# A change to a kernel

A Trainium2 kernel in raw Bass. Each change is traced through the code before it is run; then its result is given, and at the end why.

## The inputs

From the reference program:

~~~python
D_MODEL = 1024
BATCH = 1
SEQ = 256
DEPTH = 2
ATTN_HEADS = 8
ATTN_KV_HEADS = 2
ATTN_HEAD_DIM = D_MODEL // ATTN_HEADS
ATTN_WIDTH = ATTN_HEADS * ATTN_HEAD_DIM
ATTN_KV_WIDTH = ATTN_KV_HEADS * ATTN_HEAD_DIM
ATTN_ROT_DIM = ATTN_HEAD_DIM // 4
IDX_HEADS = 8
IDX_DIM = 64
IDX_ROT_DIM = IDX_DIM // 4
INDEX_TOPK = 256
Q_BLOCK = 128
ROPE_THETA = 500000.0
GDN_HEADS = 8
GDN_DK = 128
GDN_DV = 128
GDN_QK_WIDTH = GDN_HEADS * GDN_DK
GDN_WIDTH = GDN_HEADS * GDN_DV
GDN_QKV_WIDTH = 2 * GDN_QK_WIDTH + GDN_WIDTH
CONV_K = 4
CHUNK = 64
N_BRANCH = 2
NORM_EPS = 1e-6
IN_SPLITS = [
    ATTN_WIDTH,
    ATTN_KV_WIDTH,
    ATTN_KV_WIDTH,
    ATTN_WIDTH,
    IDX_HEADS * IDX_DIM,
    IDX_DIM,
    IDX_HEADS,
    GDN_QKV_WIDTH,
    GDN_WIDTH,
    GDN_HEADS,
    GDN_HEADS,
    N_BRANCH * D_MODEL,
]
IN_COLS = sum(IN_SPLITS)
IN_SPLIT_IDX = [sum(IN_SPLITS[:i + 1]) for i in range(len(IN_SPLITS) - 1)]
N_MIXERS = 4
HEADS_PER_GROUP = 4
NSA_HEADS = HEADS_PER_GROUP
def setup_inputs(seed=0):
    out = dict(first_inputs(seed))
    for name, value in second_inputs(seed + 1).items():
        if name != "x":
            out[name + "_2"] = value
    return out
def setup_inputs(seed=0):
    import zlib
    import numpy as np
    out = dict(_drawn_inputs(seed))
    spreads = {}
    factors = {'gdn_norm_gain': 2.714,
     'nsa_qk_gain_2': 4.113,
     'diff_qk_gain_2': 3.167,
     'gla_norm_2': 3.37,
     'hgrn_norm_2': 3.337,
     'ple_norm_2': 38.636,
     'diff_lambda_2': 4.219,
     'diff_norm_2': 5.619,
     'norm_ffn_2': 3.002}
    for name, (base, spread) in spreads.items():
        noise = np.random.default_rng([zlib.crc32(name.encode()), seed]).standard_normal(out[name].shape)
        drawn = base * np.exp(spread * noise) if base else spread * noise
        out[name] = __import__('jax').numpy.asarray(drawn.astype(out[name].dtype))
    for name, factor in factors.items():
        out[name] = (out[name] * factor).astype(out[name].dtype)
    return out
~~~

## The kernel

This version passes the check below. Parts that the changes do not touch are left out, as marked.

~~~python
import math
from contextlib import ExitStack
import numpy as np
import concourse.bass as bass
from concourse import mybir
P = 128
S = 256
T = S // P
D = 1024
KD = D // P
DEPTH = 2
F32 = mybir.dt.float32
# ... lines 13 to 18 left out
NONCAUSAL = -3.0e38
# ... lines 20 to 27 left out
HD = 64
# ... lines 29 to 31 left out
FF = 3584
NE = 8
PLE = 256
# ... lines 35 to 41 stand in the diff
        sems = {}
        def sem(name):
            if name not in sems:
                sems[name] = ctx.enter_context(nc.semaphore(name))
            return sems[name]
# ... lines 47 to 68 left out
        X = x_t[:, :].rearrange("p (t d) -> p t d", t=T)
        ht_t = sb("hT", KD * S)
        HT = ht_t[:, :].rearrange("p (k s) -> p k s", k=KD)
# ... lines 72 to 75 left out
        ring = sb("ring", RING * HALF)
        ident_t = sb("ident", P)
        IDENT = ident_t[:, :]
# ... lines 79 to 86 left out
        iota_t = sb("iota", P)
# ... lines 88 to 98 left out
        GAINC = cols_t[:, 0:64]
        TAPS = cols_t[:, 64:256].rearrange("p (l k c) -> p l k c", l=DEPTH, k=CONV)
        rows_t = sb("param_rows", 2440)
        at = [0]
# ... lines 103 to 138 left out
        def view(a, n):
            assert a + n <= AREA
            return area[:, a:a + n]
        psum = ctx.enter_context(nc.psum_tensor("psum", [P, 8, 512], F32))
        PS = psum[:, :, :]
        def banks(a, n):
            return PS[:, a:a + n, :].rearrange("p b c -> p (b c)")
# ... lines 146 to 149 left out
            def do(self, ins):
                self.n += 1
                ins.then_inc(self.own, 1)
                self.eng.wait_ge(self.own, self.n)
            def after(self, ins, name):
                told[name] = told.get(name, 0) + 1
                self.eng.wait_ge(signal(name), reached(name, told[name]))
            def fence(self):
                self.fences += 1
                self.eng.drain().then_inc(sem("fence"), 1)
                self.eng.wait_ge(sem("fence"), 4 * self.fences)
        WOVEN = ("p1", "zb", "gate")
# ... lines 162 to 168 stand in the diff
        def tile(group, w, c0, n, evac, nk=KD):
            per = nk if nk * n <= HALF else nk // 2
            first = len(LOADS)
            for k in range(0, nk, per):
                LOADS.append(((per, n), [(None, kview(w)[:, k:k + per, c0:c0 + n])]))
            bank = 0 if group[0] in WOVEN else 2 * (len(TILES) % 2)
            TILES.append(dict(group=group, n=n, c0=c0, evac=evac, first=first, halves=nk // per, per=per, nk=nk,
                              end=len(LOADS), bank=bank))
        def span(group, w, c0, c1, evac, nk=KD):
# ... lines 178 to 189 left out
        for L in range(DEPTH):
            span(("u", L), A["w_in_2"][L], 0, COLS2, "act")
            CMPW[L] = len(LOADS)
            for q in range(4):
                src = A["nsa_cmp_w1_2"][L].rearrange("j (l d) n -> j d l n", d=HD)
                LOADS.append(((8, 256), [(j, src[j, :, 8 * q:8 * q + 8, :]) for j in range(2)]))
            span(("out2", L), A["w_out_2"][L], 0, D, "dve")
            if L % 2 == 0:
                for c in range(0, FF, 512):
                    tile(("ffn", L), A["ffn_w_gate_2"][0], c, 512, "act")
                    tile(("ffn", L), A["ffn_w_up_2"][0], c, 512, "dve")
                DOWN[L] = len(LOADS)
                for k in range(0, FF // P, 2):
# ... lines 203 to 217 stand in the diff
            kind = TILES[g]["evac"]
            return "gemm_out_" + kind, sum(1 for d in TILES[:g + 1] if d["evac"] == kind)
# ... lines 220 to 226 stand in the diff
            before = [b for b in range(g) if TILES[b]["bank"] == TILES[g]["bank"]]
            if before:
                name, value = evacuated(before[-1])
                pe.wait_ge(sem(name), value)
        def gemm_steps(pe, gs, lhs, whole=None):
            for g in gs:
                d = TILES[g]
                gemm_begin(pe, g)
                for h in range(d["halves"]):
# ... lines 236 to 240 left out
                    for k in range(d["per"]):
# ... lines 242 to 245 left out
                        if (k + 1) % max(1, d["per"] // 4) == 0:
                            if k == d["per"] - 1:
                                last.then_inc(sem("weights_used"), 1)
# ... lines 249 to 275 left out
        def transposes(blocks, bank0):
            for b, block in enumerate(blocks):
                for t in range(T):
                    src = block(t)
# ... lines 280 to 283 left out
        def bc(ap, shape):
            return ap.to_broadcast(shape)
        def norm_act(s, n):
# ... lines 287 to 292 left out
            s.after(nc.scalar.activation(XN[:, 1, :], X[:, 1, :], ACT.Square, accum_out=SS[:, 1:2]).then_inc(sem("norm_sums"), 1), "norm_sums")
            s.eng.wait_ge(sem("norm_means"), n + 1)
            s.after(nc.scalar.activation(RT, MSQ, ACT.Sqrt).then_inc(sem("norm_roots"), 1), "norm_roots")
        def norm_dve(s, n, gain):
            s.eng.wait_ge(sem("norm_sums"), n + 1)
            s.after(nc.vector.tensor_scalar(MSQ, SS, 1.0 / D, EPS, ALU.mult, ALU.add).then_inc(sem("norm_means"), 1), "norm_means")
# ... lines 299 to 318 left out
        U = view(0, T * (QKV0)).rearrange("p (t c) -> p t c", t=T)
# ... lines 320 to 351 left out
                            last.then_inc(sem("weights_used"), 1)
# ... lines 353 to 358 left out
        def proj1_act(s, L):
# ... lines 360 to 371 left out
            for j, g in enumerate(group("qkv", L)):
                s.eng.wait_ge(sem("weights_used"), used(TILES[g]["end"] - 1))
                src = acc(g).rearrange("p b (j s) -> p (b j) s", j=2)
# ... lines 375 to 390 left out
                s.eng.wait_ge(sem("weights_used"), used(TILES[g]["end"] - 1))
# ... lines 392 to 395 left out
        SG = [xn_t[:, 1024 * i:1024 * i + 1024].rearrange("p (t c) -> p t c", t=T) for i in range(2)]
        def woven_act(s, names, L):
            for name in names:
                for i, g in enumerate(group(name, L)):
# ... lines 400 to 402 left out
                    s.eng.wait_ge(sem("weights_used"), used(d["end"] - 1))
                    a, b = d["c0"], d["c0"] + d["n"]
                    if name == "p1":
                        parts = [(U[:, :, max(a, lo):min(b, hi)], max(a, lo), min(b, hi), f) for lo, hi, f in
                                 ((0, Z0, ACT.Copy), (Z0, QI0, ACT.Silu), (QI0, QKV0, ACT.Copy))
                                 if max(a, lo) < min(b, hi)]
                    elif name == "zb":
                        parts = [(P1B[:, :, a - ZB0:b - ZB0], a, b, ACT.Silu)]
                    else:
                        if i >= 2:
                            s.eng.wait_ge(sem("gated"), 4 * L + i - 1)
                        parts = [(SG[i % 2], a, b, ACT.Sigmoid)]
                    for dst, lo, hi, f in parts[:-1]:
                        s.do(nc.scalar.activation(dst, acc(g)[:, :, lo - a:hi - a], f))
                    dst, lo, hi, f = parts[-1]
# ... lines 418 to 489 left out
        def gdn_pe(pe, L):
# ... lines 491 to 498 left out
            for c in range(2):
# ... lines 500 to 517 left out
                for lv in range(1, LEVELS):
                    base = ((2 * L + c) * (LEVELS - 1) + lv - 1) * 2
# ... lines 520 to 633 left out
        def gdn_pool(s, L):
            for c in range(2):
                for lv in range(1, LEVELS):
                    for u in range(2):
                        base = ((2 * L + c) * (LEVELS - 1) + lv - 1) * 2
# ... lines 639 to 841 left out
        def rope(s, v, half, f0, tmp):
# ... lines 843 to 847 left out
            for t in range(T):
                at, bt, ct, st, u, w = a[:, t], b[:, t], cos[:, t], sin[:, t], t1[:, t], t2[:, t]
# ... lines 850 to 911 left out
        def dsa_pool(s, L):
            for t in range(T):
                s.eng.wait_ge(sem("dsa_index"), 2 * L + t + 1)
                v = ISC[:, 0:(t + 1) * P]
                s.after(nc.gpsimd.affine_select(out=v, in_=v, compare_op=ALU.is_ge, fill=NONCAUSAL, base=t * P,
                                                pattern=[[-1, (t + 1) * P]], channel_multiplier=1)
# ... lines 918 to 985 left out
                s.eng.wait_ge(sem("weights_used"), used(d["end"] - 1))
# ... lines 987 to 1022 left out
                s.eng.wait_ge(sem("weights_used"), used(d["end"] - 1))
                s.after(nc.scalar.activation(U2[:, :, d["c0"]:d["c0"] + d["n"]], acc(g)[:, :, 0:d["n"]], ACT.Copy).then_inc(sem("gemm_out_act"), 1), "gemm_out_act")
# ... lines 1025 to 1064 left out
                last.then_inc(sem("weights_used"), 1)
# ... lines 1066 to 1134 left out
            s.eng.wait_ge(sem("weights_used"), used(CMPW[L] + 3))
# ... lines 1136 to 1177 left out
        def prep_dve(s, L):
# ... lines 1179 to 1189 left out
            for i, (c, g) in enumerate(((KS0, 6), (KW0, 8))):
                src = bc(U2[:, :, c:c + HD].unsqueeze(2), [P, T, 2, HD])
# ... lines 1192 to 1323 left out
        def gla_pe(pe, L):
# ... lines 1325 to 1329 left out
            def out(u):
# ... lines 1331 to 1335 left out
                dst = PS[:, 3, (4 * t + h) * HD:(4 * t + h + 1) * HD]
# ... lines 1337 to 1457 left out
        def post_dve(s, L):
# ... lines 1459 to 1473 left out
            s.after(nc.vector.tensor_tensor(MIX[:, :, 768:D], MIX[:, :, 768:D], U2[:, :, ROG0:ROG0 + 256], ALU.mult).then_inc(sem("mix_ready"), 1), "mix_ready")
# ... lines 1475 to 1477 left out
        def ffn_pe(pe, L):
            gs = group("ffn", L)
            def turn(f):
                pe.wait_ge(sem("gemm_out_dve"), evacuated(gs[2 * f + 1])[1])
                if f >= 2:
                    pe.wait_ge(sem("ffn_HT"), f - 1)
                transposes([(lambda t, j=j: HTOK[f % 2][:, t, j * P:(j + 1) * P]) for j in range(4)], 4 + 2 * (f % 2))\
                    .then_inc(sem("ffn_T"), 1)
# ... lines 1486 to 1492 left out
            for i in range(14):
# ... lines 1494 to 1502 left out
                last.then_inc(sem("weights_used"), 1)
        def ffn_act(s, L):
            gs = group("ffn", L)
            def back(f):
                s.eng.wait_ge(sem("ffn_T"), f + 1)
                b = 4 + 2 * (f % 2)
                s.after(nc.scalar.activation(HFT[:, 4 * f:4 * f + 4, :], banks(b, 2).rearrange("p (k s) -> p k s", k=4),
                                            ACT.Copy).then_inc(sem("ffn_HT"), 1), "ffn_HT")
            for f in range(7):
                s.eng.wait_ge(sem("weights_used"), used(TILES[gs[2 * f]]["end"] - 1))
                if f >= 2:
                    s.eng.wait_ge(sem("gemm_out_dve"), evacuated(gs[2 * f - 3])[1])
                s.after(nc.scalar.activation(SGF[f % 2], acc(gs[2 * f]), ACT.Silu).then_inc(sem("gemm_out_act"), 1), "gemm_out_act")
# ... lines 1516 to 1519 left out
        def ffn_dve(s, L):
            gs = group("ffn", L)
            for f in range(7):
                g = gs[2 * f + 1]
                s.eng.wait_ge(sem("weights_used"), used(TILES[g]["end"] - 1))
# ... lines 1525 to 1528 left out
            s.eng.wait_ge(sem("weights_used"), used(DOWN[L] + 13))
            s.after(nc.vector.tensor_tensor(x_t[:, :], x_t[:, :], banks(0, 4), ALU.add).then_inc(sem("x_updated"), 1), "x_updated")
# ... lines 1531 to 1542 left out
        def ple_act(s, L):
            s.eng.wait_ge(sem("ple_T"), L + 1)
            s.after(nc.scalar.activation(PPT, PS[:, 4, :].rearrange("p (k s) -> p k s", k=2), ACT.Copy).then_inc(sem("ple_pT"), 1), "ple_pT")
            for g in group("pg", L):
                d = TILES[g]
                s.eng.wait_ge(sem("weights_used"), used(d["end"] - 1))
                s.after(nc.scalar.activation(SGP[:, :, d["c0"]:d["c0"] + 512], acc(g), ACT.Sigmoid).then_inc(sem("gemm_out_act"), 1), "gemm_out_act")
        def ple_dve(s, L):
            s.eng.wait_ge(sem("gemm_out_act"), evacuated(group("pg", L)[-1])[1])
            for g in group("pp", L):
                d = TILES[g]
                c = slice(d["c0"], d["c0"] + 512)
                s.eng.wait_ge(sem("weights_used"), used(d["end"] - 1))
# ... lines 1556 to 1600 stand in the diff
            for t in range(T):
                for k in range(KD):
                    last = nc.tensor.matmul(PS[:, 4, t * NE:(t + 1) * NE], ht_lhs(k, t), ROUTER[:, k, :],
                                            start=k == 0, stop=k == KD - 1)
# ... lines 1605 to 1607 left out
            nc.tensor.matmul(PS[:, 5, NE:2 * NE], ONES, MASK[:, 0, :], start=True, stop=False)
            nc.tensor.matmul(PS[:, 5, NE:2 * NE], SUPPER, MASK[:, 1, :], start=False, stop=True)
            nc.tensor.matmul(PS[:, 5, 2 * NE:3 * NE], ONES, MASK[:, 0, :], start=True, stop=False)
# ... lines 1611 to 1617 stand in the diff
                s.do(nc.vector.max(TOP[:, t, :], LOGX[:, t, 0:NE]))
            s.do(nc.vector.tensor_copy(RPL[:, :, 0:2], TOP[:, :, 0:2]))
            for t in range(T):
                s.do(nc.vector.match_replace(out=LW[:, t, 0:14], in_to_replace=RPL[:, t, :],
                                             in_values=LOGX[:, t, 0:14], imm_value=TAKEN))
            s.after(nc.vector.tensor_scalar(MASK, LW[:, :, 0:NE], TAKEN, None, ALU.is_equal).then_inc(sem("moe_mask"), 1), "moe_mask")
            s.after(nc.vector.tensor_tensor(EXPL, LOGX[:, :, 0:NE], bc(TOP[:, :, 0:1], [P, T, NE]), ALU.subtract).then_inc(sem("moe_shifted"), 1), "moe_shifted")
# ... lines 1625 to 1631 left out
                                                ALU.add, ALU.mult))
            s.do(nc.vector.tensor_scalar(SLOT, SLOT, -1.0, None, ALU.add))
            s.do(nc.vector.tensor_reduce(CNT, PS[:, 5, 2 * NE:3 * NE], AX.X, ALU.max))
# ... lines 1635 to 1786 stand in the diff
        def rows_of(a):
            return a.rearrange("a b -> (a b)") if len(a.shape) == 2 else a.rearrange("a b c -> (a b c)")
        PARAMS = [(R_GDN, A["gdn_norm_gain"]), (R_KI, A["idx_k_gain"]), (R_DT, A["dt_bias"]), (R_EA, A["a_log"]),
# ... lines 1790 to 1809 left out
        def load_params(eng, a, b):
            for dst, src in OTHERS[a:b]:
                eng.dma_start(dst, src, allow_slow_non_contiguous=True).then_inc(sem("params"), 16)
        N_COLS, N_PARAMS = 4 + DEPTH, len(OTHERS)
        assert N_PARAMS <= 32
        def setup_pool(s):
            g = nc.gpsimd
            def triangle(dst, fill_where_not, base, step, cm, op=ALU.is_ge):
                s.do(g.affine_select(out=dst, in_=dst, compare_op=op, fill=fill_where_not, base=base,
                                     pattern=step, channel_multiplier=cm))
            s.do(g.memset(IDENT, 0.0))
            s.after(g.affine_select(out=IDENT, in_=IDENT, compare_op=ALU.not_equal, fill=1.0, base=0,
                                   pattern=[[-1, P]], channel_multiplier=1).then_inc(sem("ident_ready"), 1), "ident_ready")
# ... lines 1823 to 1847 left out
            for t in range(T):
                s.do(g.memset(CB[:, t, :], 0.0))
                triangle(CB[:, t, :], NEG, t * P, [[-1, S]], 1)
                s.do(g.memset(COK[:, t, :], 1.0))
# ... lines 1852 to 1858 stand in the diff
            pe.wait_ge(sem("col_params"), 16 * N_COLS)
            nc.tensor.transpose(PS[:, 0, 0:64], PSTAGE[0:64, 0, :], IDENT[0:64, 0:64])
            for L in range(DEPTH):
# ... lines 1862 to 1867 left out
        def setup_dve(s):
            s.eng.wait_ge(sem("params"), 16 * N_PARAMS)
            s.eng.wait_ge(sem("consts_ready"), 1)
            for L in range(DEPTH):
# ... lines 1872 to 1874 left out
                s.after(nc.vector.tensor_reduce(LAMS, LAMP.rearrange("p (a d) -> p a d", a=2), AX.X, ALU.add).then_inc(sem("lam_sum"), 1), "lam_sum")
# ... lines 1876 to 1905 left out
        def _(sp):
            sp.dma_start(X, A["x"].rearrange("b (t p) d -> p (b t) d", p=P)).then_inc(sem("x_loaded"), 16)
# ... lines 1908 to 1926 stand in the diff
        @block.gpsimd
        def _(pool):
# ... lines 1929 to 1937 left out
            pool.dma_start(RFINAL, A["final_gain"].partition_broadcast(P)).then_inc(sem("final_gain"), 16)
# ... lines 1939 to 1949 left out
        def _(act):
# ... lines 1951 to 1967 left out
            for L in range(DEPTH):
# ... lines 1969 to 1981 left out
                    ffn_act(s, L)
                else:
# ... lines 1984 to 1990 stand in the diff
                ple_act(s, L)
                s.fence()
        @block.vector
        def _(dve):
# ... lines 1995 to 2013 left out
            s.after(nc.vector.tensor_tensor(X, XN, bc(RFINAL.unsqueeze(1), [P, T, D]), ALU.mult).then_inc(sem("x_updated"), 1), "x_updated")
            s.fence()
            for L in range(DEPTH):
# ... lines 2017 to 2029 left out
                else:
                    route_dve(s)
# ... lines 2032 to 2039 stand in the diff
                    s.after(nc.vector.tensor_copy(SS[:, 0:1], SS[:, 0:1]).then_inc(sem("x_updated"), 1), "x_updated")
                s.fence()
                norm_dve(s, n, GAINC[:, 48 + 8 * L:56 + 8 * L])
# ... lines 2043 to 2047 left out
        def _(pe):
# ... lines 2049 to 2067 left out
            for L in range(DEPTH):
# ... lines 2069 to 2083 left out
                s.fence()
                if L % 2 == 0:
                    ffn_pe(pe, L)
# ... lines 2087 to 2093 stand in the diff
                ht += 1
                pe.wait_ge(sem("ht_ready"), 2 * ht - 1)
                ple_pe(pe, L, 2 * ht)
# ... lines 2097 to 2104 left out
OVER = 128
# ... lines 2106 to 2118 left out
~~~

## The check

Each version is built for the chip and then run in the instruction-level simulator with its race detector on. The run must end, and the outputs must be finite and agree with the reference within bounds. A version can fail by a data race, a semaphore race, a deadlock, NaN or inf, wrong values, a read of memory that it has not written, or a refusal by the build. The simulator fills memory that was never written with NaN and refuses most reads of bytes that still belong to an earlier tile.

## Change 1, to the kernel above

~~~diff
--- before.py
+++ after.py
@@ -35,7 +35,14 @@
 LEVELS = 7
 RING = 7
 HALF = 2048
-PER_EXPERT = 2 * 7 * 2 + 14
+PIECE = 448
+GROUP = 2 * PIECE
+MOE_RING = 8
+MOE_SLOT = 4 * PIECE
+DOWN_SLOTS = 16
+PER_EXPERT = 4 * 8 + DOWN_SLOTS
+CAP = 96
+BLOCKS = CAP // 32
 def blocks_kernel(nc, A, out):
     ctx = ExitStack()
     with ctx:
@@ -162,7 +169,7 @@
         TILES, LOADS = [], []
         def half_view(n, shape):
             k, w = shape
-            r = n % RING
+            r = slot_of(n)
             return ring[:, r * HALF:r * HALF + k * w].rearrange("p (k w) -> p k w", k=k)
         def kview(w):
             return w.rearrange("(k p) n -> p k n", p=P)
@@ -203,15 +210,27 @@
                     LOADS.append(((2, D), [(None, kview(A["ffn_w_down_2"][0])[:, k:k + 2, :])]))
             else:
                 MOE0 = len(LOADS)
+                MOE1 = MOE0 + NE * PER_EXPERT
                 for _ in range(NE * PER_EXPERT):
                     LOADS.append(None)
             span(("pg", L), A["ple_w_gate_2"][L], 0, D, "act")
             span(("pp", L), A["ple_w_proj_2"][L], 0, D, "dve", PLE // P)
+        def slot_of(n):
+            return (n - MOE1 if n >= MOE1 else n - MOE0) % RING
         LANDED, counts = [], [0] * RING
         for n, load in enumerate(LOADS):
-            counts[n % RING] += 16 * (len(load[1]) if load else 1)
-            LANDED.append(counts[n % RING])
-        assert PER_EXPERT % RING == 0
+            if load:
+                counts[slot_of(n)] += 16 * len(load[1])
+            LANDED.append(counts[slot_of(n)])
+        assert PER_EXPERT % MOE_RING == 0 and RING * HALF == MOE_RING * MOE_SLOT
+        def freed_before(n):
+            if MOE0 <= n < MOE0 + MOE_RING:
+                return MOE0 - RING + ((n - MOE0 + 1) * MOE_SLOT - 1) // HALF + 1
+            if MOE1 <= n < MOE1 + RING:
+                return MOE1 - MOE_RING + ((n - MOE1 + 1) * HALF - 1) // MOE_SLOT + 1
+            if MOE0 <= n < MOE1:
+                return n - MOE_RING + 1
+            return n - RING + 1
         def group(name, L):
             return [g for g, d in enumerate(TILES) if d["group"] == (name, L)]
         def evacuated(g):
@@ -220,7 +239,7 @@
         def acc(g):
             return PS[:, TILES[g]["bank"]:TILES[g]["bank"] + 2, :]
         def landed(eng, n):
-            eng.wait_ge(sem(f"landed{n % RING}"), LANDED[n])
+            eng.wait_ge(sem(f"landed{slot_of(n)}"), LANDED[n])
         def used(n):
             return n + 1
         def gemm_begin(pe, g):
@@ -1556,45 +1575,60 @@
                 s.after(nc.vector.tensor_tensor(TMP, SGP[:, :, c], acc(g), ALU.mult).then_inc(sem("gemm_out_dve"), 1), "gemm_out_dve")
                 s.do(nc.vector.tensor_tensor(X[:, :, c], X[:, :, c], TMP, ALU.add))
             s.after(nc.vector.tensor_copy(SS[:, 0:1], SS[:, 0:1]).then_inc(sem("x_updated"), 1), "x_updated")
-        SLOTS = 128
-        PALL = view(0, T * NE * SLOTS).rearrange("p (t e s) -> p t e s", t=T, e=NE)
-        WSEL = view(2048, T * NE * SLOTS).rearrange("p (t e s) -> p t e s", t=T, e=NE)
-        PWT = view(4096, NE * S).rearrange("p (e s) -> p e s", e=NE)
-        PWE = view(6144, S)
-        XG = view(6400, KD * SLOTS).rearrange("p (k s) -> p k s", k=KD)
-        HET = view(7424, (FF // P) * SLOTS).rearrange("p (k s) -> p k s", s=SLOTS)
-        SGE = [view(11008 + 512 * i, 512) for i in range(2)]
-        HE = [view(12032 + 512 * i, 512) for i in range(2)]
-        YE = view(13056, D)
-        LOGX = view(14080, T * 16).rearrange("p (t e) -> p t e", t=T)
-        LW = view(14112, T * 16).rearrange("p (t e) -> p t e", t=T)
-        RPL, TOP = view(14144, 16).rearrange("p (t e) -> p t e", t=T), view(14160, 16).rearrange("p (t e) -> p t e", t=T)
-        MASK, EXPL, COMB, SLOT = [view(14176 + 16 * i, 16).rearrange("p (t e) -> p t e", t=T) for i in range(4)]
-        ESUM, CNT = view(14240, 2), view(14242, 1)
-        MTMP = view(14248, 16).rearrange("p (t e) -> p t e", t=T)
+        PALL = view(0, T * (NE + 1) * CAP).rearrange("p (t e s) -> p t e s", t=T, e=NE + 1)
+        WSEL = view(1728, T * NE * CAP).rearrange("p (t e s) -> p t e s", t=T, e=NE)
+        PWT = view(3264, NE * S).rearrange("p (e s) -> p e s", e=NE)
+        PWE = view(5312, S)
+        XG = view(5568, KD * CAP).rearrange("p (k s) -> p k s", k=KD)
+        HET = view(6336, 7 * BLOCKS * P).rearrange("p (c b s) -> p c b s", c=7, b=BLOCKS)
+        SGE = view(9024, BLOCKS * PIECE).rearrange("p (b n) -> p b n", b=BLOCKS)
+        HE = view(10368, BLOCKS * GROUP).rearrange("p (b n) -> p b n", b=BLOCKS)
+        YE = view(13056, BLOCKS * 256).rearrange("p (b n) -> p b n", b=BLOCKS)
+        YT = view(13824, D)
+        ROUTE = 14848
+        LOGX = view(ROUTE, T * 16).rearrange("p (t e) -> p t e", t=T)
+        LW = view(ROUTE + 32, T * 16).rearrange("p (t e) -> p t e", t=T)
+        RPL, TOP = [view(ROUTE + 64 + 16 * i, 16).rearrange("p (t e) -> p t e", t=T) for i in range(2)]
+        MASK, EXPL, COMB, SLOT = [view(ROUTE + 96 + 16 * i, 16).rearrange("p (t e) -> p t e", t=T) for i in range(4)]
+        ESUM, CNT = view(ROUTE + 160, 2), view(ROUTE + 162, 1)
         cnt_i = sb("busiest_expert", 1, I32)
-        IOTA = iota_t[:, :]
-        def gate_tile(pe, r, e, j0, bank):
-            for h in range(2):
-                w = expert_half(pe, r, e, j0 + h, (4, 512))
-                for k in range(4):
-                    last = nc.tensor.matmul(PS[:, bank, :], XG[:, 4 * h + k, :], w[:, k, :],
-                                            start=h + k == 0, stop=h == 1 and k == 3)
-                last.then_inc(sem(("weights_used", "o_used")[r]), 1)
-        def expert_half(eng, r, e, j, shape):
-            n = MOE0 + j
+        IOTA = iota_t[:, 0:CAP]
+        def expert_slot(j, a, n):
+            c = (j % MOE_RING) * MOE_SLOT + a
+            return ring[:, c:c + n]
+        def expert_parts(e, j):
+            if j < 32:
+                q, k = divmod(j, 8)
+                v = A[("moe_w_gate_2", "moe_w_up_2")[q % 2]].rearrange("x e (k p) (j n) -> p (x e k) j n", p=P, j=4)
+                c = PIECE * (q // 2)
+                return [(expert_slot(j, 0, MOE_SLOT).rearrange("p (a j n) -> p a j n", a=1, j=4),
+                         v[:, bass.ds(e * KD + k, 1), :, c:c + PIECE])]
+            v = A["moe_w_down_2"].rearrange("x e (k p) n -> p (x e k) n", p=P)
+            parts, at, end = [], 7 * (j - 32), 7 * (j - 32) + 7
+            while at < end:
+                upto = min(end, at // 4 * 4 + 4)
+                n = 256 * (upto - at)
+                parts.append((expert_slot(j, 256 * (at - 7 * (j - 32)), n).rearrange("p (a n) -> p a n", a=1),
+                              v[:, bass.ds(e * (FF // P) + down_chunk(at // 4), 1), 256 * (at % 4):256 * (at % 4) + n]))
+                at = upto
+            return parts
+        def down_chunk(i):
+            return 7 * (i % 4) + i // 4
+        PER_SLOT = [sum(16 * len(expert_parts(0, j)) for j in range(i, PER_EXPERT, MOE_RING)) for i in range(MOE_RING)]
+        def expert_landed(eng, r, e, j):
+            i = j % MOE_RING
+            upto = sum(16 * len(expert_parts(0, a)) for a in range(i, j + 1, MOE_RING))
             if r == 0:
-                eng.wait_ge(sem(f"landed{n % RING}"), e * (16 * PER_EXPERT // RING) + LANDED[n])
+                eng.wait_ge(sem(f"moe_landed{i}"), e * PER_SLOT[i] + upto)
             else:
-                eng.wait_ge(sem(f"o_landed{n % RING}"), e * (16 * PER_EXPERT // RING) + 16 * (j // RING + 1))
-            return half_view(n, shape)
+                eng.wait_ge(sem(f"o_landed{i}"), e * PER_SLOT[i] + (upto + (r - 1) * NE * PER_SLOT[i]))
         def expert_used(eng, r, e, j):
             if r == 0:
-                eng.wait_ge(sem("weights_used"), e * PER_EXPERT + MOE0 + j)
+                eng.wait_ge(sem("weights_used"), e * PER_EXPERT + (MOE0 + j))
             else:
-                eng.wait_ge(sem("o_used"), e * PER_EXPERT + j)
-        PASS = dict(placed=1, placedT=1, PWT=1, PWE=NE + 1, YE=NE + 1, gather=NE, XG=NE, scatter=NE + 1, added=NE + 1,
-                    sg=7 * NE, h=7 * NE, T=7 * NE, HT=7 * NE)
+                eng.wait_ge(sem("o_used"), e * PER_EXPERT + (j + (r - 1) * NE * PER_EXPERT))
+        PASS = dict(placed=1, placedT=1, PWT=1, PWE=NE + 1, YE=3 * NE + 3, YT=NE + 1, gather=NE + 1, XG=NE + 1,
+                    scatter=2 * NE + 2, added=2 * NE + 2, sg=2 * NE, h=2 * NE, T=7 * NE, HT=7 * NE, down=3 * NE)
         def ms(name):
             return sem("moe_" + name)
         def route_pe(pe):
@@ -1611,7 +1645,7 @@
             nc.tensor.matmul(PS[:, 5, 2 * NE:3 * NE], ONES, MASK[:, 1, :], start=False, stop=True)\
                 .then_inc(sem("moe_places"), 1)
         def route_dve(s):
-            s.do(nc.vector.memset(view(14080, 192), NONCAUSAL))
+            s.do(nc.vector.memset(view(ROUTE, 192), NONCAUSAL))
             s.eng.wait_ge(sem("moe_logits"), 1)
             s.do(nc.vector.tensor_copy(LOGX[:, :, 0:NE], PS[:, 4, 0:2 * NE].rearrange("p (t e) -> p t e", t=T)))
             for t in range(T):
@@ -1635,152 +1669,195 @@
             s.after(nc.vector.tensor_copy(cnt_i[:, :], CNT).then_inc(sem("moe_count"), 1), "moe_count")
         def pass_dve(s, r):
             if r:
-                s.do(nc.vector.tensor_scalar(SLOT, SLOT, -float(SLOTS), None, ALU.add))
-            for t in range(T):
-                s.do(nc.vector.tensor_tensor(PALL[:, t], bc(IOTA.unsqueeze(1), [P, NE, SLOTS]),
-                                             bc(SLOT[:, t].unsqueeze(2), [P, NE, SLOTS]), ALU.is_equal))
-                ins = nc.vector.tensor_tensor(WSEL[:, t], PALL[:, t], bc(COMB[:, t].unsqueeze(2), [P, NE, SLOTS]),
+                s.do(nc.vector.tensor_scalar(SLOT, SLOT, -float(CAP), None, ALU.add))
+            s.do(nc.vector.memset(PALL[:, :, NE, :], 0.0))
+            for t in range(T):
+                s.do(nc.vector.tensor_tensor(PALL[:, t, 0:NE, :], bc(IOTA.unsqueeze(1), [P, NE, CAP]),
+                                             bc(SLOT[:, t].unsqueeze(2), [P, NE, CAP]), ALU.is_equal))
+                ins = nc.vector.tensor_tensor(WSEL[:, t], PALL[:, t, 0:NE, :], bc(COMB[:, t].unsqueeze(2), [P, NE, CAP]),
                                               ALU.mult)
                 if t == 0:
                     s.do(ins)
             ins.then_inc(ms("placed"), 1)
             nc.vector.memset(PWE, 0.0).then_inc(ms("PWE"), 1)
-            nc.vector.memset(YE, 0.0).then_inc(ms("YE"), 1)
-            s.eng.wait_ge(ms("YE"), 1 + r * PASS["YE"])
+            nc.vector.memset(YT, 0.0).then_inc(ms("YT"), 1)
+            for b in range(BLOCKS):
+                nc.vector.memset(YE[:, b, :], 0.0).then_inc(ms("YE"), 1)
+            s.eng.wait_ge(ms("YE"), 3 + r * PASS["YE"])
         def pass_pe(pe, r):
-            pe.wait_ge(ms("placed"), 1 + r * PASS["placed"])
-            for e in range(NE):
-                for t in range(T):
-                    c = ((e % 2) * T + t) * SLOTS
-                    last = nc.tensor.transpose(PS[:, 4 + e // 2, c:c + SLOTS], WSEL[:, t, e, :], IDENT)
-            last.then_inc(ms("placedT"), 1)
-            pe.wait_ge(ms("PWT"), 1 + r * PASS["PWT"])
-            def scatter(e):
-                pe.wait_ge(ms("PWE"), e + 1 + r * PASS["PWE"])
-                for t, b in ((0, 6), (1, 2)):
-                    for dh in range(2):
-                        last = nc.tensor.matmul(PS[:, b + dh, :], PWE[:, t * P:(t + 1) * P],
-                                                YE[:, 512 * dh:512 * dh + 512], start=True, stop=True)
-                last.then_inc(ms("scatter"), 1)
-            with pe.Fori(0, NE) as e:
-                pe.wait_ge(ms("YE"), e + 1 + r * PASS["YE"])
+            def gather(e):
                 for k in range(KD):
                     for t in range(T):
-                        last = nc.tensor.matmul(PS[:, 4 + k // 4, (k % 4) * SLOTS:(k % 4 + 1) * SLOTS],
+                        last = nc.tensor.matmul(PS[:, 6 + k // 4, (k % 4) * CAP:(k % 4 + 1) * CAP],
                                                 XN[:, t, k * P:(k + 1) * P],
                                                 PALL[:, t, bass.ds(e, 1), :].rearrange("p a s -> p (a s)"),
                                                 start=t == 0, stop=t == 1)
                 last.then_inc(ms("gather"), 1)
-                scatter(e)
-                def turn(f):
-                    pe.wait_ge(ms("h"), e * 7 + (f + 1) + r * PASS["h"])
-                    if f >= 2:
-                        pe.wait_ge(ms("HT"), e * 7 + (f - 1) + r * PASS["HT"])
-                    for j in range(4):
-                        last = nc.tensor.transpose(PS[:, 6 + f % 2, j * SLOTS:(j + 1) * SLOTS],
-                                                   HE[f % 2][:, j * P:(j + 1) * P], IDENT)
-                    last.then_inc(ms("T"), 1)
-                for f in range(7):
-                    if f == 0:
-                        pe.wait_ge(ms("XG"), e + 1 + r * PASS["XG"])
-                    if f >= 2:
-                        pe.wait_ge(ms("sg"), e * 7 + (f - 1) + r * PASS["sg"])
-                    gate_tile(pe, r, e, 4 * f, f % 2)
-                    if f == 0:
-                        pe.wait_ge(ms("added"), e + 1 + r * PASS["added"])
-                    if f >= 2:
-                        pe.wait_ge(ms("h"), e * 7 + (f - 1) + r * PASS["h"])
-                    gate_tile(pe, r, e, 4 * f + 2, 2 + f % 2)
-                    if f:
-                        turn(f - 1)
-                turn(6)
-                pe.wait_ge(ms("HT"), e * 7 + 7 + r * PASS["HT"])
-                for i in range(14):
-                    w = expert_half(pe, r, e, 28 + i, (2, D))
-                    for k in range(2):
-                        for dh in range(2):
-                            last = nc.tensor.matmul(PS[:, 4 + dh, :], HET[:, 2 * i + k, :],
-                                                    w[:, k, 512 * dh:512 * dh + 512], start=i + k == 0,
-                                                    stop=i == 13 and k == 1)
-                    last.then_inc(sem(("weights_used", "o_used")[r]), 1)
-            pe.wait_ge(ms("YE"), NE + 1 + r * PASS["YE"])
-            scatter(NE)
+            def scatter(t):
+                for dh in range(2):
+                    last = nc.tensor.matmul(PS[:, 6 + dh, :], PWE[0:CAP, t * P:(t + 1) * P],
+                                            YT[0:CAP, 512 * dh:512 * dh + 512], start=True, stop=True)
+                last.then_inc(ms("scatter"), 1)
+            def piece(e, q):
+                for k in range(KD):
+                    expert_landed(pe, r, e, 8 * q + k)
+                    for b in range(BLOCKS):
+                        if q == 0 and k == 0:
+                            pe.wait_ge(ms("YE"), 3 * e + (b + 1 + r * PASS["YE"]))
+                        for j in range(4):
+                            last = nc.tensor.matmul(PS[32 * j:32 * j + 32, 3 * (q % 2) + b, 0:PIECE],
+                                                    XG[:, k, 32 * b:32 * b + 32],
+                                                    expert_slot(8 * q + k, PIECE * j, PIECE),
+                                                    start=k == 0, stop=k == KD - 1)
+                    last.then_inc(sem(("weights_used", "o_used", "o_used")[r]), 1)
+            def turn(e, c):
+                pe.wait_ge(ms("h"), 2 * e + (1 if c < 3 else 2) + r * PASS["h"])
+                if c >= 2:
+                    pe.wait_ge(ms("HT"), 7 * e + (c - 1) + r * PASS["HT"])
+                for b in range(BLOCKS):
+                    last = nc.tensor.transpose(PS[:, 6 + c % 2, b * P:(b + 1) * P], HE[:, b, c * P:(c + 1) * P], IDENT)
+                last.then_inc(ms("T"), 1)
+            def down_matmul(i, b, jj):
+                flat = 4 * i + jj
+                return nc.tensor.matmul(PS[32 * jj:32 * jj + 32, b, 0:256],
+                                        HET[:, i // 4, b, 32 * (i % 4):32 * (i % 4) + 32],
+                                        expert_slot(32 + flat // 7, 256 * (flat % 7), 256),
+                                        start=i == 0, stop=i == 27)
+            def down(e, c):
+                pe.wait_ge(ms("HT"), 7 * e + (c + 1) + r * PASS["HT"])
+                for i in range(4 * c, 4 * c + 4):
+                    for jj in range(4):
+                        if i == jj == 0 or (4 * i + jj) % 7 == 0:
+                            expert_landed(pe, r, e, 32 + (4 * i + jj) // 7)
+                    for b in range(BLOCKS):
+                        for jj in range(4):
+                            last = down_matmul(i, b, jj)
+                    if (4 * i + 4) // 7 > 4 * i // 7:
+                        last.then_inc(sem(("weights_used", "o_used", "o_used")[r]), 1)
+            def down_last(e):
+                pe.wait_ge(ms("HT"), 7 * e + 7 + r * PASS["HT"])
+                for q in (14, 15):
+                    expert_landed(pe, r, e, 32 + q)
+                for b in range(BLOCKS):
+                    for i in range(24, 28):
+                        for jj in range(4):
+                            last = down_matmul(i, b, jj)
+                            if b == 2 and i == 27 and jj < 3:
+                                last.then_inc(sem(("weights_used", "o_used", "o_used")[r]), 1)
+                    last.then_inc(ms("down"), 1)
+            pe.wait_ge(ms("placed"), 1 + r * PASS["placed"])
+            gather(0)
+            for e in range(NE):
+                for t in range(T):
+                    c = ((e % 2) * T + t) * P
+                    last = nc.tensor.transpose(PS[0:CAP, 2 + e // 2, c:c + P], WSEL[:, t, e, :], IDENT)
+            last.then_inc(ms("placedT"), 1)
+            pe.wait_ge(ms("PWT"), 1 + r * PASS["PWT"])
+            with pe.Fori(0, NE) as e:
+                pe.wait_ge(ms("XG"), e + 1 + r * PASS["XG"])
+                piece(e, 0)
+                pe.wait_ge(ms("PWE"), e + 1 + r * PASS["PWE"])
+                pe.wait_ge(ms("YT"), e + 1 + r * PASS["YT"])
+                scatter(0)
+                piece(e, 1)
+                pe.wait_ge(ms("added"), 2 * e + 1 + r * PASS["added"])
+                scatter(1)
+                pe.wait_ge(ms("sg"), 2 * e + 1 + r * PASS["sg"])
+                piece(e, 2)
+                pe.wait_ge(ms("added"), 2 * e + 2 + r * PASS["added"])
+                for c in range(3):
+                    turn(e, c)
+                piece(e, 3)
+                pe.wait_ge(ms("sg"), 2 * e + 2 + r * PASS["sg"])
+                down(e, 0)
+                turn(e, 3)
+                turn(e, 4)
+                down(e, 1)
+                turn(e, 5)
+                turn(e, 6)
+                down(e, 2)
+                pe.wait_ge(ms("HT"), 7 * e + 7 + r * PASS["HT"])
+                gather(e + 1)
+                down(e, 3)
+                down(e, 4)
+                down(e, 5)
+                down_last(e)
+            pe.wait_ge(ms("PWE"), NE + 1 + r * PASS["PWE"])
+            pe.wait_ge(ms("YT"), NE + 1 + r * PASS["YT"])
+            pe.wait_ge(ms("XG"), NE + 1 + r * PASS["XG"])
+            scatter(0)
+            pe.wait_ge(ms("added"), 2 * NE + 1 + r * PASS["added"])
+            scatter(1)
         def pass_act(act, r):
             act.wait_ge(ms("placedT"), 1 + r * PASS["placedT"])
-            nc.scalar.activation(PWT, banks(4, 4).rearrange("p (e s) -> p e s", e=NE), ACT.Copy)\
-                .then_inc(ms("PWT"), 1)
+            nc.scalar.activation(PWT[0:CAP], PS[0:CAP, 2:6, :].rearrange("p b c -> p (b c)")
+                                 .rearrange("p (e s) -> p e s", e=NE), ACT.Copy).then_inc(ms("PWT"), 1)
             act.wait_ge(ms("PWT"), 1 + r * PASS["PWT"])
             with act.Fori(0, NE) as e:
-                act.wait_ge(ms("XG"), e + 1 + r * PASS["XG"])
-                act.wait_ge(ms("scatter"), e + 1 + r * PASS["scatter"])
-                nc.scalar.activation(PWE, PWT[:, bass.ds(e, 1), :].rearrange("p a s -> p (a s)"), ACT.Copy)\
+                def gate(p):
+                    expert_used(act, r, e, 16 * p + 8)
+                    if p:
+                        act.wait_ge(ms("h"), 2 * e + 1 + r * PASS["h"])
+                    nc.scalar.activation(SGE, PS[:, 0:3, 0:PIECE], ACT.Silu).then_inc(ms("sg"), 1)
+                gate(0)
+                act.wait_ge(ms("scatter"), 2 * e + 2 + r * PASS["scatter"])
+                nc.scalar.activation(PWE[0:CAP], PWT[0:CAP, bass.ds(e, 1), :].rearrange("p a s -> p (a s)"), ACT.Copy)\
                     .then_inc(ms("PWE"), 1)
-                def back(f):
-                    act.wait_ge(ms("T"), e * 7 + (f + 1) + r * PASS["T"])
-                    nc.scalar.activation(HET[:, 4 * f:4 * f + 4, :],
-                                         PS[:, 6 + f % 2, :].rearrange("p (k s) -> p k s", k=4), ACT.Copy)\
-                        .then_inc(ms("HT"), 1)
-                for f in range(7):
-                    expert_used(act, r, e, 4 * f + 2)
-                    if f >= 2:
-                        act.wait_ge(ms("h"), e * 7 + (f - 1) + r * PASS["h"])
-                    nc.scalar.activation(SGE[f % 2], PS[:, f % 2, :], ACT.Silu).then_inc(ms("sg"), 1)
-                    if f >= 1:
-                        back(f - 1)
-                back(6)
-                expert_used(act, r, e, PER_EXPERT)
-                nc.scalar.activation(YE, banks(4, 2), ACT.Copy).then_inc(ms("YE"), 1)
+                gate(1)
+                for c in range(7):
+                    act.wait_ge(ms("T"), 7 * e + (c + 1) + r * PASS["T"])
+                    nc.scalar.activation(HET[:, c], PS[:, 6 + c % 2, 0:BLOCKS * P].rearrange("p (b s) -> p b s", b=BLOCKS),
+                                         ACT.Copy).then_inc(ms("HT"), 1)
+                act.wait_ge(ms("YT"), e + 1 + r * PASS["YT"])
+                for b in range(BLOCKS):
+                    act.wait_ge(ms("down"), 3 * e + (b + 1) + r * PASS["down"])
+                    nc.scalar.activation(YE[:, b, :], PS[:, b, 0:256], ACT.Copy).then_inc(ms("YE"), 1)
         def pass_loop_dve(s, r):
             dve = s.eng
-            def add(e):
-                dve.wait_ge(ms("scatter"), e + 1 + r * PASS["scatter"])
-                nc.vector.tensor_tensor(X[:, 0, :], X[:, 0, :], banks(6, 2), ALU.add)
-                return nc.vector.tensor_tensor(X[:, 1, :], X[:, 1, :], banks(2, 2), ALU.add)
+            def evacuate(e):
+                dve.wait_ge(ms("gather"), e + (1 + r * PASS["gather"]))
+                nc.vector.tensor_tensor(XG.rearrange("p (b k) s -> p b k s", b=2),
+                                        PS[:, 6:8, 0:4 * CAP].rearrange("p b (k s) -> p b k s", k=4),
+                                        bc(GAINC[:, 40:48].rearrange("p (b k) -> p b k", b=2).unsqueeze(3),
+                                           [P, 2, 4, CAP]), ALU.mult).then_inc(ms("XG"), 1)
+            def add(e, t):
+                dve.wait_ge(ms("scatter"), 2 * e + (t + 1 + r * PASS["scatter"]))
+                nc.vector.tensor_tensor(X[:, t, :], X[:, t, :], banks(6, 2), ALU.add).then_inc(ms("added"), 1)
+            def hidden(e, p):
+                expert_used(dve, r, e, 16 * p + 16)
+                dve.wait_ge(ms("sg"), 2 * e + (p + 1) + r * PASS["sg"])
+                nc.vector.tensor_tensor(HE[:, :, PIECE * p:PIECE * p + PIECE], SGE, PS[:, 3:6, 0:PIECE], ALU.mult)\
+                    .then_inc(ms("h"), 1)
+            evacuate(0)
             with dve.Fori(0, NE) as e:
-                dve.wait_ge(ms("gather"), e + 1 + r * PASS["gather"])
-                nc.vector.tensor_tensor(XG, banks(4, 2).rearrange("p (k s) -> p k s", k=KD),
-                                        bc(GAINC[:, 40:48].unsqueeze(2), [P, KD, SLOTS]), ALU.mult)\
-                    .then_inc(ms("XG"), 1)
-                add(e).then_inc(ms("added"), 1)
-                dve.wait_ge(ms("added"), e + 1 + r * PASS["added"])
-                for f in range(7):
-                    expert_used(dve, r, e, 4 * f + 4)
-                    dve.wait_ge(ms("sg"), e * 7 + (f + 1) + r * PASS["sg"])
-                    if f >= 2:
-                        dve.wait_ge(ms("T"), e * 7 + (f - 1) + r * PASS["T"])
-                    nc.vector.tensor_tensor(HE[f % 2], SGE[f % 2], PS[:, 2 + f % 2, :], ALU.mult)\
-                        .then_inc(ms("h"), 1)
-            add(NE).then_inc(ms("added"), 1)
-            dve.wait_ge(ms("added"), NE + 1 + r * PASS["added"])
+                add(e, 0)
+                hidden(e, 0)
+                add(e, 1)
+                hidden(e, 1)
+                evacuate(e + 1)
+                for b in range(BLOCKS):
+                    dve.wait_ge(ms("YE"), 3 * e + (b + 4 + r * PASS["YE"]))
+                    for j in range(4):
+                        ins = nc.vector.tensor_copy(YT[32 * b:32 * b + 32, 256 * j:256 * j + 256],
+                                                    YE[32 * j:32 * j + 32, b, :])
+                ins.then_inc(ms("YT"), 1)
+            add(NE, 0)
+            add(NE, 1)
+            dve.wait_ge(ms("added"), 2 * NE + 2 + r * PASS["added"])
         def pass_loads(sp, r):
-            def src(name, k0, nk, c0, n):
-                return A[name].rearrange("x e (k p) n -> p (x e k) n", p=P), k0, nk, c0, n
             with sp.Fori(0, NE) as e:
                 for j in range(PER_EXPERT):
-                    if j < 28:
-                        f, q = divmod(j, 4)
-                        v = A[("moe_w_gate_2", "moe_w_up_2")[q // 2]].rearrange("x e (k p) n -> p (x e k) n", p=P)
-                        source = v[:, bass.ds(e * KD + 4 * (q % 2), 4), 512 * f:512 * f + 512]
-                        dst = half_view(MOE0 + j, (4, 512))
+                    if j < MOE_RING:
+                        sp.wait_ge(ms("YE"), 3 * e + (3 + r * PASS["YE"]))
                     else:
-                        v = A["moe_w_down_2"].rearrange("x e (k p) n -> p (x e k) n", p=P)
-                        source = v[:, bass.ds(e * (FF // P) + 2 * (j - 28), 2), :]
-                        dst = half_view(MOE0 + j, (2, D))
-                    if r == 0:
-                        sp.wait_ge(sem("weights_used"), e * PER_EXPERT + (MOE0 + j - RING + 1))
-                        sp.dma_start(dst, source).then_inc(sem(f"landed{(MOE0 + j) % RING}"), 16)
-                    else:
-                        if j < RING:
-                            sp.wait_ge(ms("scatter"), e + 1 + 1 * PASS["scatter"])
-                        else:
-                            sp.wait_ge(sem("o_used"), e * PER_EXPERT + (j - RING + 1))
-                        sp.dma_start(dst, source).then_inc(sem(f"o_landed{(MOE0 + j) % RING}"), 16)
-            if r:
-                sp.wait_ge(ms("scatter"), NE + 1 + r * PASS["scatter"])
+                        sp.wait_ge(sem("o_used"), e * PER_EXPERT + (j - MOE_RING + 1 + (r - 1) * NE * PER_EXPERT))
+                    for dst, src in expert_parts(e, j):
+                        sp.dma_start(dst, src).then_inc(sem(f"o_landed{j % MOE_RING}"), 16)
+            sp.wait_ge(ms("scatter"), 2 * NE + 2 + r * PASS["scatter"])
         def overflow(eng, body):
             eng.wait_ge(sem("moe_count"), 1)
             count = eng.value_load(cnt_i[0:1, 0:1], min_val=0, max_val=S)
-            with eng.If(count > OVER):
+            with eng.If(count > CAP):
                 body()
         PSTAGE = view(0, 3 * P).rearrange("p (a c) -> p a c", a=3)
         LBT = [view(512 + 16 * i, 4) for i in range(4)]
@@ -1852,7 +1929,7 @@
                 triangle(COK[:, t, :], 0.0, t * P - CMP_L + 1, [[-CMP_S, 32]], 1)
                 s.do(g.memset(CBIAS[:, t, :], 0.0))
                 triangle(CBIAS[:, t, :], NEG, t * P - CMP_L + 1, [[-CMP_S, 32]], 1)
-            s.after(g.iota(IOTA, pattern=[[1, P]], base=0, channel_multiplier=0,
+            s.after(g.iota(iota_t[:, :], pattern=[[1, P]], base=0, channel_multiplier=0,
                           allow_small_or_imprecise_dtypes=True).then_inc(sem("consts_ready"), 1), "consts_ready")
         def setup_pe(pe):
             pe.wait_ge(sem("ident_ready"), 1)
@@ -1908,19 +1985,21 @@
             load_cols(sp)
             for n, load in enumerate(LOADS):
                 if load is None:
-                    if n == MOE0:
-                        pass_loads(sp, 0)
-                    if n == MOE0 + NE * PER_EXPERT - 1:
-                        overflow(sp, lambda: pass_loads(sp, 1))
+                    sp.wait_ge(sem("weights_used"), freed_before(n))
+                    e, j = divmod(n - MOE0, PER_EXPERT)
+                    for dst, src in expert_parts(e, j):
+                        sp.dma_start(dst, src).then_inc(sem(f"moe_landed{j % MOE_RING}"), 16)
+                    if n == MOE1 - 1:
+                        overflow(sp, lambda: (pass_loads(sp, 1), pass_loads(sp, 2)))
                     continue
                 shape, parts = load
                 if n >= RING:
-                    sp.wait_ge(sem("weights_used"), n - RING + 1)
+                    sp.wait_ge(sem("weights_used"), freed_before(n))
                 for j, src in parts:
                     dst = half_view(n, shape)
                     if j is not None:
                         dst = dst[64 * j:64 * j + 64]
-                    sp.dma_start(dst, src).then_inc(sem(f"landed{n % RING}"), 16)
+                    sp.dma_start(dst, src).then_inc(sem(f"landed{slot_of(n)}"), 16)
             sp.wait_ge(sem("out_ready"), 1)
             sp.dma_start(out.rearrange("b (t p) d -> p (b t) d", p=P), X).then_inc(sem("out_written"), 16)
             sp.wait_ge(sem("out_written"), 16)
@@ -1984,7 +2063,7 @@
                     s.eng.wait_ge(sem("moe_shifted"), 1)
                     s.after(nc.scalar.activation(EXPL, EXPL, ACT.Exp).then_inc(sem("moe_exp"), 1), "moe_exp")
                     pass_act(act, 0)
-                    overflow(act, lambda: pass_act(act, 1))
+                    overflow(act, lambda: (pass_act(act, 1), pass_act(act, 2)))
                 s.fence()
                 norm_act(s, n)
                 n += 1
@@ -2032,8 +2111,9 @@
                     pass_dve(s, 0)
                     pass_loop_dve(s, 0)
                     def second():
-                        pass_dve(s, 1)
-                        pass_loop_dve(s, 1)
+                        for r in (1, 2):
+                            pass_dve(s, r)
+                            pass_loop_dve(s, r)
                     own = s.n
                     overflow(dve, second)
                     s.own, s.n = sem("dve_steps_after_experts"), 0
@@ -2087,7 +2167,7 @@
                 else:
                     route_pe(pe)
                     pass_pe(pe, 0)
-                    overflow(pe, lambda: pass_pe(pe, 1))
+                    overflow(pe, lambda: (pass_pe(pe, 1), pass_pe(pe, 2)))
                 s.fence()
                 norm_pe(pe, n)
                 n += 1
~~~

### Trace

1. The diff, in order.
- Constants: PIECE 448, MOE_RING 8, MOE_SLOT 1792, DOWN_SLOTS 16, PER_EXPERT 48, CAP 96, BLOCKS 3.
- `slot_of`, `LANDED`, `freed_before`, `landed`: the ring's slot and semaphore numbering around MOE0 and MOE1.
- Area views: PALL with NE+1 experts, YT new, ROUTE at 14848, HE, SGE, YE in blocks.
- `expert_parts`, `expert_landed`, `expert_used`, PASS: weights per 1792-column slot.
- `pass_dve`, `pass_pe`, `pass_act`, `pass_loop_dve`: banks 0-2, 3-5 and 6-7, semaphores moe_*.
- `pass_loads` for r = 1, 2; pass 0 loads unrolled on sp; overflow at CAP; iota over the full tile.

2. Ring sizes. 7*2048 = 14336 = 8*1792, and 48 % 8 = 0, so the assertion holds. For n = MOE0+k the slot covers columns 1792k to 1792k+1791. k = 0 needs half 0, load MOE0-7, threshold MOE0-6; k = 7 needs half 6, threshold MOE0. The formula gives both. For MOE1+6 it gives MOE1-8+7+1 = MOE1. Nothing is missing in the arithmetic; what each count proves is left to step 8.

3. Weight layout. Gate and up: ff index = 896j + 448(q//2) + n, landing on partitions 32j..32j+31 of bank 3(q%2)+b. Transposing chunk c puts ff chunk 7j+c at HET[:, c, b, 32j:]. `down_chunk(i)` = 7(i%4)+i//4 names that chunk for i = 4c+j. Down flats 4i+jj run 0 to 111, seven to a slot, 16 slots. The output column quarter jj lands on partition 32jj, and the copies into `YT[32 * b:..., 256 * j:...]` undo this. The values agree.

4. Is any semaphore count off per pass? gather: 1 before the loop plus 8 = 9, and gather(8) reads `PALL[:, :, NE, :]`, zeroed by a memset. XG 9, scatter 16+2 = 18, added 18, YE 3+24 = 27, YT and PWE 1+8 = 9, sg and h 16, T and HT 56, down 24. PASS matches every one. Weights: four pieces give 32; `down` for c = 0 to 5 gives 96//7 = 13; `down_last` gives 3; the sum is 48. The gates at 8 and 24 and the hiddens at 16 and 32 fit.

5. Can two engines meet in a PSUM bank? piece 0 on bank b waits YE 3e+b+1, the previous evacuation. piece 2 waits sg 2e+1, after gate(0) read banks 0-2. piece 3 follows turn(e,0), which waits h 2e+1, after banks 3-5 were read. down waits sg 2e+2. Banks 6-7: scatter(0) follows the XG wait, scatter(1) waits added 2e+1, turns wait added 2e+2, turn c waits HT 7e+c-1, gather waits HT 7e+7. For e = 0 the placedT transposes in banks 2-5 are covered by the PWT wait. The Trainium skill places the collision on a bank and quadrant; no unordered pair is left here.

6. SBUF reuse. XG is rewritten by evacuate(e+1), which waits for gather(e+1), issued after piece(e,3); the Trainium skill's TensorE page says matmuls complete in program order, so piece 3's reads are done. YT is rewritten after DVE has waited scatter 2e+2. act rewrites YE after YT e+1. gate(0) rewrites SGE for e+1 after act waited the T counts, which follow h 2e+2. PWE is rewritten after scatter 2e+2. All are closed by those waits.

7. New reads and operands. YT and PWE are filled by memset and counted before scatter(0) at e = 0 (`YT` >= 1, `PWE` >= 1). scatter reads partitions 0:96 only; PWT is read on 0:96 only, which act wrote. GpSimd gets no PSUM operand. Column tiles start at 0, 32, 64, 96. The area's top is ROUTE+192 = 15040 against 14272 before; AREA's value is left out, so that space check cannot be formed.

8. When is a weight slot released? In `down`, the increment sits on `last`, the b = 2, jj = 3 matmul, so all readers precede it. In `down_last` the increment is placed by
`if b == 2 and i == 27 and jj < 3:`
so it sits on flats 108, 109 and 110 of block 2. Slot 13 holds flats 91-97 and slot 14 holds 98-104: both finish earlier. Slot 15 (j = 47) holds flats 105-111. Does its last reader come before the 48th increment? The reader of flat 111 is jj = 3, i = 27, b = 2: `expert_slot(47, 256 * 6, 256)`, ring slot 7, columns 1536-1791 of the slot. It is issued after the 48th increment and carries only `last.then_inc(ms("down"), 1)`.

9. Who overwrites ring slot 7 next? For e = 0, the load of expert 1, j = 7, is n = MOE0+55, waiting `weights_used` >= n-8+1 = MOE0+48. That value is reached when jj = 2 completes. The DMA then writes all 1792 columns of ring slot 7, including 1536-1791, which jj = 3 still has to read. Could another wait on sp order them? In pass 0 sp waits only `freed_before(n)` on weights_used; no wait on moe_down or moe_YE stands there. In order completion on TensorE only says jj = 3 finishes after jj = 2, not before a DMA released by jj = 2.

10. Does it repeat? It does so between each pair of successive experts, and at MOE1+6, whose threshold MOE1 is the same 48th increment of the last expert. The r >= 1 loads differ: for j < 8 they wait `ms("YE")` at 3e+3+27r, which follows the `down` increment of the final matmul, so they are safe there. Pass 0 lacks such a link.

11. Remaining places. Part loads: PER_SLOT sums all parts of a slot and the wait is for the full total, with the next load to that slot issued only after PE has passed that wait. YE is incremented by DVE and act, but act's first YE write follows PE's wait for YE >= 3, so no wait is ambiguous. No wait cycle appears: evacuate(0) needs only gather(0), which needs only placed.

12. Weighing. Counts, layout and banks hold. The one open access pair is the last matmul's read of ring slot 7 against the next expert's DMA. In time the matmul would usually finish before the DMA's bytes arrive, so values would likely be right, but no semaphore orders them on any schedule. The forecast is a data race reported by the detector; the doubt is whether it looks at ordering or at times.

Verdict before the run: it fails with a data race (chance of passing: 22 in 100).

### Result

The version failed with a data race.

~~~text
RaceCondition: Single-core race (core 0)
WRITE(ring) without proper synchronization with prior op READ(ring) which is PE instruction #4415, but this WRITE is only synchronized with PE instructions through #4414. The current op is SDMA packets on HWDGE queue of SP (qSPDynamicHW) engines 0,1,2,3,4,5,6,7,8,9,10,11,12,13,14,15 (#268 on engine 0).
Prior Instruction I-12490 :  PE Matmult out=[dt.float32@psum_set+394240:[[4096, 32], [1, 256]]] in=[dt.float32@ring_set+14080:[[14336, 128], [1, 256]], dt.float32@area_set+8992:[[22720, 128], [1, 32]]] start_tensor_calc=False stop_tensor_calc=True tile_size=(128, 32) tile_position=(0, 96)  update:S[moe_down]++1
Current Instruction I-543 :  SP DMACopy wait:S[weights_used]>=222 out=[dt.float32@ring_set+12544:[[14336, 128], [448, 4], [1, 448]]] in=[dt.float32@in_moe_w_gate_2_dram_set+6881280:[[896, 512], [1, 1], [1, 448]]] queue=qSPDynamicHW mode=Copy oob_is_err=True cce_op=AluOpType.bypass single_packet=False ant_dge_precooked=False  update:S[moe_landed7]+=16
~~~

## Trying a fix

Steps 8 and 9 found it: PE #4415 is the final `down_last` matmul (tile (0, 96), `moe_down`), outside the `weights_used` >= 222 that releases the `moe_landed7` write. The 48th increment must ride on that matmul; this also mends `MOE1 + 6`, and act can wait on it.

~~~diff
--- before.py
+++ after.py
@@ -1629,5 +1629,5 @@
                 eng.wait_ge(sem("o_used"), e * PER_EXPERT + (j + (r - 1) * NE * PER_EXPERT))
         PASS = dict(placed=1, placedT=1, PWT=1, PWE=NE + 1, YE=3 * NE + 3, YT=NE + 1, gather=NE + 1, XG=NE + 1,
-                    scatter=2 * NE + 2, added=2 * NE + 2, sg=2 * NE, h=2 * NE, T=7 * NE, HT=7 * NE, down=3 * NE)
+                    scatter=2 * NE + 2, added=2 * NE + 2, sg=2 * NE, h=2 * NE, T=7 * NE, HT=7 * NE, down=2 * NE)
         def ms(name):
             return sem("moe_" + name)
@@ -1743,7 +1743,8 @@
                         for jj in range(4):
                             last = down_matmul(i, b, jj)
-                            if b == 2 and i == 27 and jj < 3:
+                            if b == 2 and i == 27 and jj > 0:
                                 last.then_inc(sem(("weights_used", "o_used", "o_used")[r]), 1)
-                    last.then_inc(ms("down"), 1)
+                    if b < 2:
+                        last.then_inc(ms("down"), 1)
             pe.wait_ge(ms("placed"), 1 + r * PASS["placed"])
             gather(0)
@@ -1811,5 +1812,8 @@
                 act.wait_ge(ms("YT"), e + 1 + r * PASS["YT"])
                 for b in range(BLOCKS):
-                    act.wait_ge(ms("down"), 3 * e + (b + 1) + r * PASS["down"])
+                    if b < 2:
+                        act.wait_ge(ms("down"), 2 * e + (b + 1) + r * PASS["down"])
+                    else:
+                        expert_used(act, r, e, PER_EXPERT)
                     nc.scalar.activation(YE[:, b, :], PS[:, b, 0:256], ACT.Copy).then_inc(ms("YE"), 1)
         def pass_loop_dve(s, r):
~~~

The three increments move to flats 109, 110 and 111 of block 2, so count 48 proves every read of the last slot. Block 2 no longer raises `moe_down`: act waits for `PER_EXPERT` instead, and `down` falls to two per expert in its wait and in `PASS`. The count per expert stays 48, and no cycle is added, since that wait needs only PE work already queued. The remaining risk is a second fault hidden behind the first race. Chance of passing: 77 in 100.

The patched version passed the check.

The run confirms that the order now holds; the patched version was not run on a chip. The patch cures the fault. Counts 46 and 47 now come a matmul later, on flats 109 and 110, though slots 13 and 14 end at 97 and 104. "this also mends `MOE1 + 6`" is false: `LOADS` ends at MOE1+5, and no other place needs mending.

## Why change 1 failed

The deciding rule comes from the code and the message: a wait covers PE only up to the instruction that made the increment it counts. Before the change each weight half's `weights_used` sat on its own last matmul, and act waited `expert_used(act, r, e, PER_EXPERT)`. On a chip the overlap is unordered too, but the skill's HWDGE first-byte figure, about 0.6 µs, makes the matmul likely finish first; the failing version was not run on a chip.

The trace in hindsight. The forecast before the run was right. Step 8 decided it by asking which matmul reads flat 111, and step 9 named the load, j = 7 of expert 1, with its threshold MOE0+48; the message confirms both.

Step 7 left the area sum open because AREA is not printed; the message's area row of 22720 elements is above 15040, so that doubt closes. Step 12's doubt about whether the detector judges ordering or time is settled: it objected to missing synchronization. Its "would usually finish" is an estimate no run shows.

Step 10 is false in its second site: it also placed the race at a load MOE1+6, which does not exist, and the try repeated it. The MoE layer is the last one, and after MOE1 only `pg` (two 512-column tiles of two halves each) and `pp` (two tiles of one load each) append to `LOADS`, so the last load is MOE1+5. Its threshold is MOE1-1, in the failing version the 47th increment of the last expert, on flat 109, after the last reader (flat 104) of ring slot 6, the last slot that it touches. The race is therefore only between successive experts. The patched version moves that increment to flat 110, which is also after that reader.

To carry over. When a change moves or adds buffer-release increments, find the last reader of every slot and check that the releasing increment sits on that reader or on an instruction that completes after it, or that another wait orders the overwrite after that reader, as `moe_YE` does in the later passes.
